# A change to a kernel

A Trainium2 kernel in raw Bass. Each change is traced through the code before it is run; then its result is given, and at the end why.

## The inputs

From the reference program:

~~~python
D_MODEL = 1024
BATCH = 1
SEQ = 256
DEPTH = 2
N_MIXERS = 2
N_ATTN_LAYERS = (DEPTH + 1) // 2
N_SGU_LAYERS = DEPTH // 2
N_HEADS = 16
N_KV_HEADS = 4
HEAD_DIM = 64
Q_PER_KV = N_HEADS // N_KV_HEADS
WINDOW = 128
BLOCK = 128
Q_DIM = N_HEADS * HEAD_DIM
KV_DIM = N_KV_HEADS * HEAD_DIM
QKV_DIM = Q_DIM + 2 * KV_DIM
ALIBI_MAX_BIAS = 8.0
CHUNK = 128
SGU_HALF = 3 * D_MODEL
N_SGU_GROUPS = 8
SGU_GROUP_DIM = SGU_HALF // N_SGU_GROUPS
D_FF = 2816
CONV_WIDTH = 3
EPS = 1e-6
DEPTH_2 = 1
D_SSM = D_MODEL
SSM_HEAD_DIM = 64
SSM_HEADS = D_SSM // SSM_HEAD_DIM
SSM_GROUPS = 2
SSM_STATE = 128
CONV_WIDTH_2 = 5
D_XBC = D_SSM + 2 * SSM_GROUPS * SSM_STATE
ATTN_HEAD_DIM = 64
ATTN_HEADS = D_MODEL // ATTN_HEAD_DIM
ATTN_KV_HEADS = 4
D_ATTN = ATTN_HEADS * ATTN_HEAD_DIM
D_KV = ATTN_KV_HEADS * ATTN_HEAD_DIM
D_MIX = D_SSM + D_ATTN
D_FF_2 = 4 * D_MODEL
IN_SIZES = (D_SSM, D_XBC, 2 * SSM_HEADS, D_ATTN, D_KV, D_KV)
D_IN = sum(IN_SIZES)
_drawn_inputs = setup_inputs
def setup_inputs(seed=0):
    out = dict(first_inputs(seed))
    for name, value in second_inputs(seed + 1).items():
        if name != "x":
            out[name + "_2"] = value
    return out
def setup_inputs(seed=0):
    import zlib
    import numpy as np
    out = dict(_drawn_inputs(seed))
    spreads = {}
    factors = {'sgu_ln_g': 3.365,
     'sgu_ln_b': 8.0,
     'ffn_conv_b': 3.192,
     'conv_b_2': 8.0,
     'd_skip_2': 5.5,
     'ssm_norm_2': 2.898,
     'attn_sink_2': 8.0,
     'norm_mlp_post_2': 3.059}
    for name, (base, spread) in spreads.items():
        noise = np.random.default_rng([zlib.crc32(name.encode()), seed]).standard_normal(out[name].shape)
        drawn = base * np.exp(spread * noise) if base else spread * noise
        out[name] = __import__('jax').numpy.asarray(drawn.astype(out[name].dtype))
    for name, factor in factors.items():
        out[name] = (out[name] * factor).astype(out[name].dtype)
    return out
~~~

## The kernel

This version passes the check below. Parts that the changes do not touch are left out, as marked.

~~~python
import math
from collections import namedtuple
import concourse.bass as bass
import numpy as np
from concourse import mybir
F32 = mybir.dt.float32
F32R = mybir.dt.float32r
ACT = mybir.ActivationFunctionType
ALU = mybir.AluOpType
AX = mybir.AxisListType
P = 128
SEQ = 256
TT = SEQ // P
D = 1024
KT = D // P
EPS = 1e-6
HEADS, KV_HEADS, DH = 16, 4, 64
REP = HEADS // KV_HEADS
# ... lines 19 to 24 left out
FT = 2816 // P
# ... lines 26 to 31 left out
RING = 6
WARM_FIRST, WARM = 2, 4
HELD = 4
UNIT = 1024
# ... lines 36 to 38 left out
N_SGV = N_FFN0 + 3 * FT
# ... lines 40 to 42 left out
N_MIX = N_FFN1 + 3 * FT
# ... lines 44 to 64 left out
def build(nc, w, x_in, cols_in, misc_in, tables_in, rows_in, ws_in, wdt_in, out):
# ... lines 66 to 72 left out
    w_hi = sb("w_hi", [P, RING, UNIT], F32R)
    w_lo = sb("w_lo", [P, RING, UNIT], F32R)
    x = sb("x", [P, TT, D])
    both = sb("both", [P, 2, 2 * KT, SEQ], F32R)
    a_hi, a_lo = both[:, 0], both[:, 1]
# ... lines 78 to 82 left out
    wdt_hi = sb("wdt_hi", [P, KT, 32], F32R)
    wdt_lo = sb("wdt_lo", [P, KT, 32], F32R)
# ... lines 85 to 87 left out
    ps = nc.alloc_psum_tensor("ps", [P, 8, 512], F32)
# ... lines 89 to 100 left out
    raw_loaded = [sem(f"raw_loaded{s}") for s in range(RING)]
    hi_done = sem("hi_done")
    lo_done = sem("lo_done")
    unit_used = sem("unit_used")
# ... lines 105 to 110 left out
    def hi_of(act, n, i=0):
        s = n % RING
        act.wait_ge(raw_loaded[s], 16 * (n // RING + 1) + 16 * i)
        if n >= RING:
            act.wait_ge(unit_used, n - RING + 1 + RING * i)
        act.activation(w_hi[:, s, :], raw[:, s, :], ACT.Copy).then_inc(hi_done, 1)
    def lo_of(dve, n, i=0):
        s = n % RING
        dve.wait_ge(hi_done, n + 1 + RING * i)
        dve.tensor_tensor(w_lo[:, s, :], raw[:, s, :], w_hi[:, s, :].bitcast(F32),
                          ALU.subtract).then_inc(lo_done, 1)
    act_at, dve_at = [0], [0]
    def hi_to(act, n):
        while act_at[0] <= min(n, UNITS - 1):
            hi_of(act, act_at[0])
            act_at[0] += 1
    def lo_to(dve, n):
        while dve_at[0] <= min(n, UNITS - 1):
            lo_of(dve, dve_at[0])
            dve_at[0] += 1
    def three(pe, o, l_hi, l_lo, r_hi, r_lo, first, last):
        pe.matmul(o, l_hi, r_hi, start=first, stop=False)
        pe.matmul(o, l_hi, r_lo, start=False, stop=False)
        return pe.matmul(o, l_lo, r_hi, start=False, stop=last)
    def features(pe, n, o, i=0, pre=None):
        s = n % RING
        pe.wait_ge(lo_done, n + 1 + RING * i)
        for k in range(KT):
            if pre is not None:
                pe.wait_ge(pre.lo, pre.base + k + 1)
            c = slice(k * P, (k + 1) * P)
            mm = three(pe, o, w_hi[:, s, c], w_lo[:, s, c], a_hi[:, k, :], a_lo[:, k, :],
                       k == 0, k == KT - 1)
        mm.then_inc(unit_used, 1)
    def features_apart(pe, n, bank, i=0, pre=None):
        s = n % RING
        pe.wait_ge(lo_done, n + 1 + RING * i)
        for k in range(KT):
            if pre is not None:
                pe.wait_ge(pre.lo, pre.base + k + 1)
            for low in ((False, True), (True, False))[k % 2]:
                if low:
                    mm = pe.matmul(ps[:, bank, 0:SEQ], w_lo[:, s, tile(k)], a_hi[:, k, :], start=False, stop=False)
                else:
# ... lines 155 to 179 stand in the diff
        for k in range(nk):
            if pre is not None:
                pe.wait_ge(pre.lo, pre.base + k0 + k + 1)
            c = slice(k * width, (k + 1) * width)
            for tt in tiles:
                t = slice(tt * P, (tt + 1) * P)
                mm = three(pe, o[tt], a_hi[:, k0 + k, t], a_lo[:, k0 + k, t],
                           w_hi[:, s, c], w_lo[:, s, c], k0 + k == 0, k0 + k == KT - 1)
        if tiles[-1] == TT - 1:
            mm.then_inc(unit_used, 1)
    def accumulate(pe, n, slot, first, last, i=0, tiles=range(TT), cs=range(2)):
        s = n % RING
        if tiles[0] == 0 and cs[0] == 0:
            pe.wait_ge(lo_done, n + 1 + RING * i)
        for tt in tiles:
# ... lines 195 to 200 left out
        if tiles[-1] == TT - 1 and cs[-1] == 1:
            mm.then_inc(unit_used, 1)
        return mm
    pre_sems = signals("pre", "sum mean root inv scaled turned hi lo")
    post_sems = signals("post", "part base term sum root inv added")
    next_sems = signals("next", "sum root inv turned hi lo row row_out")
    Norm = namedtuple("Norm", "n sum mean root inv scaled turned hi lo")
    Pre = namedtuple("Pre", "lo base")
# ... lines 209 to 211 left out
    def turn_pe(pe, q, base=4, tiles=range(KT)):
# ... lines 213 to 219 left out
    def keep_warm(pe, products, bank, *after):
        pe.wait_ge(*after)
# ... lines 222 to 224 left out
        for tt in range(TT):
# ... lines 226 to 253 left out
    def turned(k, base=4):
# ... lines 255 to 257 left out
    def halves_act(act, q, g, base=4, tiles=range(KT), slot=0):
        for k in tiles:
            act.wait_ge(q.turned, KT // 2 * q.n + k // 2 + 1)
            act.activation(a_hi[:, slot + k, :], turned(k, base), ACT.Copy, scale=gain(g, k)).then_inc(q.hi, 1)
    def halves_dve(dve, q, g, base=4, tiles=range(KT), slot=0):
        for k in tiles:
            dve.wait_ge(q.hi, KT * q.n + k // 2 * 2 + 2)
            dve.scalar_tensor_tensor(a_lo[:, slot + k, :], turned(k, base), gain(g, k),
                                     a_hi[:, slot + k, :].bitcast(F32), ALU.mult,
                                     ALU.subtract).then_inc(q.lo, 1)
    def update(n, n_last, power):
        return Update(n, n_last, power, *post_sems, next_sems)
# ... lines 270 to 275 left out
    def factors_dve(dve, u):
        n = sum(v.power > 0 for v in updates[:u.n])
        dve.wait_ge(u.next.inv, TT * u.n)
        r, f = st[:, 14:14 + TT], st[:, FACTOR:FACTOR + TT]
        if u.power == 2:
            dve.tensor_tensor(f, r, r, ALU.mult).then_inc(factor_ready, 1)
        else:
            dve.tensor_copy(f, r).then_inc(factor_ready, 1)
        dve.wait_ge(factor_ready, 2 * n + 1)
        dve.scalar_tensor_tensor(st[:, FACTOR_SQ:FACTOR_SQ + TT], f, 1.0 / D, f, ALU.mult,
                                 ALU.mult).then_inc(factor_ready, 1)
    def factors_there(eng, u):
        if u.power:
            eng.wait_ge(factor_ready, 2 * sum(v.power > 0 for v in updates[:u.n + 1]))
    acc = [ps[:, 2 * tt:2 * tt + 2, :].rearrange("p a b -> p (a b)") for tt in range(TT)]
    def acc_ready(eng, u, tt, h):
        if tt and h:
            eng.wait_ge(unit_used, u.n_last + 1)
        else:
            eng.wait_ge(u.part, 2 * u.n + tt + 1)
    def after(u):
        return Pre(u.next.lo, 2 * KT * u.n + KT)
    def tile(tt):
        return slice(tt * P, (tt + 1) * P)
    def held_pe(pe, u, held, ready, turn_early):
        for tt, cs in ((0, (0, 1)), (1, (0,)), (1, (1,))):
            for n, slot in held:
                if tt == 0:
                    ready(slot)
                mm = accumulate(pe, n, slot, False, n == u.n_last, tiles=(tt,), cs=cs)
                if turn_early and tt and cs[0] and n == held[1][0]:
                    turn_tile_pe(pe, u, 0)
            if not (tt and cs[0]):
                mm.then_inc(u.part, 1)
    def spun(u, tt, k):
        right = (6, 7, 2, 3) if u.n in (0, 2) else (6, 7, 1, 2)
        bank, c = right[k // 2] if tt else 4 + k // 4, k % 2 if tt else k % 4
# ... lines 313 to 320 stand in the diff
    def row_pe(pe, u, bank):
        for tt in range(TT):
            pe.wait_ge(u.next.inv, TT * u.n + tt + 1)
            mm = pe.matmul(ps[:, bank, tile(tt)], st[:, 14 + tt:15 + tt].to_broadcast([P, P]), ident,
                           start=True, stop=True)
        mm.then_inc(u.next.row, 1)
    def row_dve(dve, rows, bank):
        dve.wait_ge(next_sems.row, rows)
        dve.tensor_copy(ROW, ps[:, bank, 0:SEQ]).then_inc(next_sems.row_out, 1)
        dve.wait_ge(next_sems.row_out, rows)
    def square_act(act, u, tt, h=None):
# ... lines 332 to 335 left out
    def root_act(act, u, tt):
        if tt:
            act.wait_ge(u.base, u.n + 1)
# ... lines 339 to 343 left out
    def next_act(act, u, tt):
        act.wait_ge(u.added, 4 * u.n + 2 * tt + 2)
        act.activation(junk[:, :], x[:, tt, :], ACT.Square,
                       accum_out=st[:, 8 + tt:9 + tt]).then_inc(u.next.sum, 1)
        act.wait_ge(u.next.sum, TT * u.n + tt + 1)
        act.activation(st[:, 12 + tt:13 + tt], st[:, 8 + tt:9 + tt], ACT.Sqrt, bias=EPS_COL,
                       scale=1.0 / D).then_inc(u.next.root, 1)
    def hi_tile_act(act, u, tt, g, tiles=range(KT)):
        for k in tiles:
            act.wait_ge(u.next.turned, KT * (TT * u.n + tt) + spun_with(tt, k))
            act.activation(a_hi[:, k, tile(tt)], spun(u, tt, k), ACT.Copy,
                           scale=gain(g, k)).then_inc(u.next.hi, 1)
    def lo_tile_dve(dve, u, tt, g):
        for k in range(KT):
            dve.wait_ge(u.next.hi, KT * (TT * u.n + tt) + spun_with(tt, k))
            dve.scalar_tensor_tensor(a_lo[:, k, tile(tt)], spun(u, tt, k), gain(g, k),
                                     a_hi[:, k, tile(tt)].bitcast(F32), ALU.mult,
                                     ALU.subtract).then_inc(u.next.lo, 1)
    def term_dve(dve, u, tt, h, r):
# ... lines 363 to 365 left out
        if tt and h == 0:
            dve.tensor_scalar(st[:, 24:25], st[:, 22:23], mean_scale(u, tt), EPS, ALU.mult,
                              ALU.add).then_inc(u.base, 1)
# ... lines 369 to 384 left out
    def half(h):
        return slice(h * D // 2, (h + 1) * D // 2)
# ... lines 387 to 417 stand in the diff
        term_dve(dve, u, 1, 0, r)
# ... lines 419 to 431 stand in the diff
            row_dve(dve, rows, 2)
        lo_to(dve, u.n_last + ahead)
    def last_update_act(act, u):
        act.preload_act_table(ACT.Sqrt)
# ... lines 436 to 441 left out
        for tt in range(TT):
# ... lines 443 to 447 left out
    def ffn_sems(name):
        return signals(name, "gate_part gate_summed copied conv gelu part summed product hi lo")
    def f_g(n0, t):
        return n0 + (2 * t if t < 2 else 3 * t - 2 if t < FT - 1 else 3 * t - 3)
    def f_out(n0, t):
        return n0 + (3 * t + 6 if t < FT - 4 else 2 * FT + t)
    def f_slot(t):
        return KT + (t % 2 if t < FT - 2 else t - FT + 4)
    def ffn_in_pe(pe, f, n0, t, i=0):
        if t >= 3:
            pe.wait_ge(f.summed, t - 1 + 2 * i)
        g_bank, u_bank = f_banks(t, i)
# ... lines 460 to 471 stand in the diff
        accumulate(pe, f_out(n0, 0), f_slot(0), True, False)
        ffn_in_pe(pe, f, n0, 3)
        pe.wait_ge(f.lo, 2)
        accumulate(pe, f_out(n0, 1), f_slot(1), False, False)
        with pe.Fori(0, (FT - 6) // 2) as i:
            for t in (4, 5):
                ffn_in_pe(pe, f, n0, t, i)
                pe.wait_ge(f.lo, t - 1 + 2 * i)
                accumulate(pe, f_out(n0, t - 2), f_slot(t), False, False, i)
        ffn_in_pe(pe, f, n0, FT - 2)
        ffn_in_pe(pe, f, n0, FT - 1)
        held = [(f_out(n0, t), f_slot(t)) for t in range(FT - HELD, FT)]
        held_pe(pe, following, held, lambda slot: pe.wait_ge(f.lo, FT - HELD + [s for _, s in held].index(slot) + 1), turn_early)
    def ffn_act_step(act, f, n0, t, i, split):
        b = t % 2
        act.wait_ge(unit_used, f_g(n0, t) + 1 + RING * i)
        if t >= 2:
            act.wait_ge(f.gate_summed, t - 1 + 2 * i)
        act.activation(F_GP[:, b, :], ps[:, f_banks(t, i)[0], SEQ:2 * SEQ], ACT.Copy).then_inc(f.gate_part, 1)
        split(0)
        act.wait_ge(f.conv, 3 * t + 3 + 6 * i)
        if t >= 2:
            act.wait_ge(f.product, t - 1 + 2 * i)
        act.activation(F_GL[:, b, :], F_CV[:, b, :], ACT.Gelu_apprx_tanh).then_inc(f.gelu, 1)
        act.wait_ge(unit_used, f_g(n0, t) + 2 + RING * i)
        if t >= 2:
            act.wait_ge(f.summed, t - 1 + 2 * i)
        act.activation(F_UP[:, b, :], ps[:, f_banks(t, i)[1], SEQ:2 * SEQ], ACT.Copy).then_inc(f.part, 1)
        split(1)
        act.wait_ge(f.product, t + 1 + 2 * i)
        if 2 <= t < FT - 2:
            act.wait_ge(unit_used, f_out(n0, t - 2) + 1 + RING * i)
        act.activation(a_hi[:, f_slot(t), :], F_PR[:, b, :], ACT.Copy).then_inc(f.hi, 1)
        split(2)
    def ffn_dve_step(dve, f, n0, layer, t, i, split):
# ... lines 507 to 529 left out
        dve.tensor_tensor(F_PR[:, b, :], F_GL[:, b, :], F_US[:, b, :], ALU.mult).then_inc(f.product, 1)
        split(1)
        dve.wait_ge(f.hi, t + 1 + 2 * i)
        dve.tensor_tensor(a_lo[:, f_slot(t), :], F_PR[:, b, :], a_hi[:, f_slot(t), :].bitcast(F32),
                          ALU.subtract).then_inc(f.lo, 1)
        split(2)
    def ffn_run(eng, step, half_of, half_to, at, n0):
        half_to(eng, n0 + 5)
        for t in range(2):
            step(t, 0, lambda j, t=t: half_to(eng, n0 + 6 + 2 * t + min(j, 1)))
        for t in range(2, 4):
            step(t, 0, lambda j, t=t: half_to(eng, f_g(n0, t) + 6 + j))
        with eng.Fori(0, (FT - 6) // 2) as i:
            for t in (4, 5):
                step(t, i, lambda j, t=t: half_of(eng, f_g(n0, t) + 6 + j, i))
        at[0] = f_g(n0, FT - 3) + 9
# ... lines 546 to 551 stand in the diff
    A_Q, A_K, A_V = cut(3072, QT, SEQ), cut(5120, KVT, SEQ), cut(5632, TT, KV_HEADS * DH)
    def qk_bank(j):
        return 4 + j % 4 if j else 0
    def qk1_pe(pe, j, pre=None):
        if j >= 4:
            pe.wait_ge(at1.qk, j - 3)
        features(pe, N_QKV1 + j, ps[:, qk_bank(j), 0:SEQ], pre=pre)
# ... lines 559 to 561 left out
    def qk1_dve(dve, j):
        dve.wait_ge(unit_used, N_QKV1 + j + 1)
# ... lines 564 to 568 left out
    def v1_dve(dve):
        dve.wait_ge(unit_used, N_QKV1 + QKT + 2)
        for tt in range(TT):
# ... lines 572 to 576 left out
        at, off = [], 0
# ... lines 578 to 586 left out
    def attn_pe(pe, q, first):
        seen, at, width = attn_plan(first)
        def scores(g, r):
            if g >= 1:
                pe.wait_ge(q.biased, REP * (g - 1) + r + 2)
            for b in range(TT):
                keys = seen[b]
                for half in range(2):
                    rows = slice(DH * half, DH * half + DH)
# ... lines 596 to 610 left out
        def values(h):
            g, r = h // REP, h % REP
            pe.wait_ge(q.copied, h + 2)
            if g >= 2 and r == 0:
                pe.wait_ge(q.lo, g - 1)
# ... lines 616 to 627 left out
    def attn_act(act, q, first):
        seen, at, width = attn_plan(first)
        def exponentials(g, heads=range(REP)):
            if heads[0] == 0:
# ... lines 632 to 634 left out
                act.activation(stq[:, g % 2, 3, :], stq[:, g % 2, 2, :], ACT.Exp).then_inc(q.exp, 1)
# ... lines 636 to 641 left out
        def copy(h):
# ... lines 643 to 645 left out
            act.activation(A_PT[:, h % 4, 0:width], ps[:, 4 + h % 2, 0:width],
                           ACT.Copy).then_inc(q.copied, 1)
        def high(g):
            act.wait_ge(q.out, REP * (g + 1))
            t = (KT if first else 0) + 2 * g
            act.activation(a_hi[:, t:t + 2, :].rearrange("p a b -> p (a b)"), ps[:, 6 + g % 2, :],
                           ACT.Copy).then_inc(q.hi, 1)
        return AttnAct(exponentials, copy, high)
    def attn_normalise(eng, q, first, g, b, done):
        seen, at, width = attn_plan(first)
        s = A_S[:, g % 3, :, at[b]:at[b] + P * len(seen[b])]
        inv = stq[:, g % 2, 6, b * REP:(b + 1) * REP].rearrange("p (r a) -> p r a", a=1)
        eng.wait_ge(q.den, 2 * g + 2)
        eng.tensor_tensor(s, s, inv.to_broadcast([P, REP, P * len(seen[b])]), ALU.mult).then_inc(done, 1)
    def attn_dve(dve, q, first, m_sink):
        seen, at, width = attn_plan(first)
# ... lines 662 to 674 left out
        def stats(g):
# ... lines 676 to 680 left out
            both = sink.rearrange("p (a r) -> p a r", a=1).to_broadcast([P, TT, REP])
            two = lambda k: stat(k).rearrange("p (b r) -> p b r", b=TT)
            dve.tensor_tensor(two(0), two(0), both, ALU.max).then_inc(q.stat, 1)
            dve.wait_ge(q.stat, 3 * g + 1)
            dve.tensor_scalar(stat(1), stat(0), -1.0, None, ALU.mult).then_inc(q.stat, 1)
            dve.tensor_tensor(two(2), both, two(0), ALU.subtract).then_inc(q.stat, 1)
# ... lines 687 to 699 left out
        def low(g):
            dve.wait_ge(q.hi, g + 1)
            t = (KT if first else 0) + 2 * g
            dve.tensor_tensor(a_lo[:, t:t + 2, :].rearrange("p a b -> p (a b)"), ps[:, 6 + g % 2, :],
                              a_hi[:, t:t + 2, :].rearrange("p a b -> p (a b)").bitcast(F32),
                              ALU.subtract).then_inc(q.lo, 1)
        return AttnDve(biased, stats, maxima, divide, low)
    def wo1(pe, k):
        pe.wait_ge(at1.lo, k // 2 + 1)
# ... lines 709 to 711 left out
    def bias1_act(act):
        act.activation(B_ONE, ident, ACT.Copy).then_inc(bias_hi, 1)
        act.wait_ge(row_loaded[0], 16)
        act.activation(B_HI, row[:, 0, :], ACT.Copy).then_inc(bias_hi, 1)
# ... lines 716 to 724 left out
    def attn1_pe(pe):
        at = attn_pe(pe, at1, True)
# ... lines 727 to 779 left out
        held_pe(pe, updates[0], [(N_WO1 + k, KT + k) for k in range(KT - HELD, KT)],
                lambda slot: pe.wait_ge(at1.lo, (slot - KT) // 2 + 1), True)
    def attn1_act(act):
        at = attn_act(act, at1, True)
# ... lines 784 to 819 left out
        at = attn_dve(dve, at1, True, M_SINK1)
# ... lines 821 to 875 left out
    g_sem = signals("sgu", "v u u_part u_summed u_scaled masked rows rows_out stat square root centre vn mixed affine gated product hi lo")
    UB = (7, 0, 3)
    VB = ((0, 3), (4, 5), (1, 2))
    def sgu_v_pe(pe, c, units=range(4), pre=None, tiles=range(TT)):
        if c >= 3:
            pe.wait_ge(g_sem.v, 2 * (c - 2))
        b = VB[c % 3]
        for k in units:
            tokens(pe, N_SGV + 4 * c + k, [ps[:, b[0], :], ps[:, b[1], :]], 2 * k, 2, 512, pre=pre, tiles=tiles)
    def sgu_spatial(pe, j, i=0):
# ... lines 886 to 888 left out
        for c in range(TT):
            g = j // 3
            rhs = G_WS[:, g, :] if isinstance(i, int) else \
                G_WS[:, bass.ds(g + 2 * i, 1), :].rearrange("p a t -> p (a t)")
            mm = pe.matmul(ps[:, 4 + j % 3, c * P:(c + 1) * P], G_VN[:, j % 3, c, :], rhs,
# ... lines 894 to 903 stand in the diff
            mm = pe.matmul(ps[:, 6 + h, :], one, G_WS[:, 4 * h:4 * h + 4, :], start=True, stop=True)
        mm.then_inc(g_sem.rows, 1)
        sgu_v_pe(pe, 2)
        pe.wait_ge(g_sem.rows_out, 1)
        row_pe(pe, u, 6)
        for c in range(3, 6):
            sgu_v_pe(pe, c)
# ... lines 911 to 926 left out
        def out_tile(j, i=0):
            pe.wait_ge(g_sem.lo, j + 1 + 6 * i)
            accumulate(pe, N_SGO + j, s_slot(j), j == 0, j == SGT - 1, i)
        pe.wait_ge(g_sem.lo, 1)
        for tt in range(TT):
# ... lines 932 to 941 left out
        def held_ready(slot):
            j = [s_slot(q) for q in range(SGT - HELD, SGT)].index(slot) + SGT - HELD
            pe.wait_ge(g_sem.lo, j + 1)
# ... lines 945 to 951 left out
    def sgu_act(act):
# ... lines 953 to 963 left out
        for c in range(SGC):
            if c == 2:
                act.wait_ge(g_sem.rows, 1)
                act.activation(G_R.rearrange("p a b -> p (a b)"), ps[:, 6:8, :].rearrange("p a b -> p (a b)"),
                               ACT.Copy).then_inc(g_sem.rows_out, 1)
            hi_to(act, N_SGV + 4 * c + 8)
            for tt in range(TT):
                act.wait_ge(unit_used, N_SGV + 4 * c + 4)
                if c == 0:
                    act.wait_ge(next_sems.inv, TT * updates[1].n + tt + 1)
# ... lines 974 to 979 left out
        def pair(p, i, split):
            for k in range(2):
                m = 2 * p + k
                act.wait_ge(unit_used, N_SGU + m + 1 + 6 * i)
                if m >= 2:
                    act.wait_ge(g_sem.u_summed, m - 1 + 6 * i)
                act.activation(pad[:, k, 2:2 + SEQ], ps[:, UB[m % 3], SEQ:2 * SEQ], ACT.Copy).then_inc(g_sem.u_part, 1)
# ... lines 987 to 989 left out
            act.activation(u, u, ACT.Gelu_apprx_tanh).then_inc(g_sem.u, 1)
# ... lines 991 to 999 left out
        def high(j, i=0):
            act.wait_ge(g_sem.product, j + 1 + 6 * i)
            if 3 <= j < SGT - 1:
                act.wait_ge(unit_used, N_SGO + j - 2 + 6 * i)
            act.activation(a_hi[:, s_slot(j), :], G_PR[:, j % 3, :], ACT.Copy).then_inc(g_sem.hi, 1)
# ... lines 1005 to 1020 left out
        act_at[0] = N_SGO
# ... lines 1022 to 1033 left out
        act_at[0] = N_SGO + 24
# ... lines 1035 to 1040 left out
    def sgu_dve(dve):
# ... lines 1042 to 1093 left out
        def gate(j, i=0):
# ... lines 1095 to 1101 left out
            if j >= 3:
                dve.wait_ge(g_sem.lo, j - 2 + 6 * i)
# ... lines 1104 to 1108 left out
            dve.tensor_tensor(G_PR[:, b, :], G_PR[:, b, :], u, ALU.mult).then_inc(g_sem.product, 1)
        def low(j, i=0):
            dve.wait_ge(g_sem.hi, j + 1 + 6 * i)
            dve.tensor_tensor(a_lo[:, s_slot(j), :], G_PR[:, j % 3, :],
                              a_hi[:, s_slot(j), :].bitcast(F32), ALU.subtract).then_inc(g_sem.lo, 1)
# ... lines 1114 to 1116 left out
        dve_at[0] = N_SGO
# ... lines 1118 to 1133 left out
        dve_at[0] = N_SGO + 24
# ... lines 1135 to 1161 left out
    x_sem = signals("xbc", "copied first conv silu turned moved")
# ... lines 1163 to 1177 left out
    def segment_act(act, j, d):
        act.wait_ge(d_sem.step, 13)
# ... lines 1180 to 1213 left out
        at = x_unit[FILL.index(name)] + 1 if n < 4 else N_SCAN + SCAN_UNITS.index(name)
# ... lines 1215 to 1218 left out
    def z_act(act, c):
        act.wait_ge(unit_used, z_used(c))
        for tt in range(TT):
# ... lines 1222 to 1227 left out
    def query_dve(dve, q, name):
        j = int(name[1:])
        dve.wait_ge(unit_used, query_at(name) + 1)
# ... lines 1231 to 1234 left out
    def mixer_in_pe(pe, u, q):
        def turn(i):
            if i not in turns:
# ... lines 1238 to 1243 stand in the diff
                mm = pe.transpose(ps[:, 6 + n % 2, tt * P:(tt + 1) * P],
                                  xbc_dst(i)[:, tt * P:(tt + 1) * P], ident)
            mm.then_inc(x_sem.turned, 1)
        def v(tt, pre):
# ... lines 1248 to 1264 stand in the diff
                dt_sums_pe(pe)
                products_pe(pe, 0)
            if i == 6:
# ... lines 1268 to 1276 left out
    def scan_turn_pe(pe, i):
        n = turns.index(i)
        pe.wait_ge(x_sem.silu, i + 1)
        pe.wait_ge(x_sem.moved, n - 1)
        for tt in range(TT):
            mm = pe.transpose(ps[:, 6 + n % 2, tt * P:(tt + 1) * P], xbc_dst(i)[:, tt * P:(tt + 1) * P], ident)
        mm.then_inc(x_sem.turned, 1)
    def move_act(act, i):
# ... lines 1285 to 1289 left out
        act.activation(dst, ps[:, 6 + n % 2, 0:SEQ].rearrange("p (a b) -> p a b", a=TT),
                       ACT.Copy).then_inc(x_sem.moved, 1)
    def mixer_in_act(act):
# ... lines 1293 to 1301 left out
            if i >= 2 and X_ORDER[i] < 8 and X_ORDER[i - 2] < 8:
                act.wait_ge(x_sem.turned, turns.index(i - 2) + 1)
            act.activation(xbc_dst(i), S_CV[:, i % 2, :], ACT.Silu).then_inc(x_sem.silu, 1)
# ... lines 1305 to 1310 stand in the diff
            if i >= 1:
                silu(i - 1)
            first_tap(i)
            if i == 0:
                dt_act(act)
            if i == 1:
                dt_log_act(act)
                act.preload_act_table(ACT.Silu)
# ... lines 1319 to 1323 left out
        act.preload_act_table(ACT.Exp)
    def mixer_in_dve(dve, q, u):
        dve.wait_ge(next_sems.inv, TT * (u.n + 1))
        for tt in range(TT):
# ... lines 1328 to 1339 stand in the diff
            dve.wait_ge(unit_used, x_unit[i] + 1)
            if i >= 2:
                dve.wait_ge(x_sem.conv, 4 * i - 4)
                dve.wait_ge(x_sem.first, i - 1)
            dve.tensor_tensor(pad[:, b, 2:2 + SEQ], ps[:, x_bank(i), 0:SEQ], ROW, ALU.mult).then_inc(x_sem.copied, 1)
            if i < XT - 1:
                lo_to(dve, x_unit[i] + 5)
# ... lines 1347 to 1354 left out
            if FILL[i]:
                lo_to(dve, x_unit[i] + 6)
# ... lines 1357 to 1364 left out
    dts = sb("dts", [P, 12, 64])
    ex = sb("ex", [P, 4, HEADS])
    ea = sb("ea", [P, 32])
# ... lines 1368 to 1379 stand in the diff
            mm = pe.transpose(ps[:, 1, SEQ + 32 * tt:SEQ + 32 * (tt + 1)], DT_T[0:32, tt * P:(tt + 1) * P],
                              ident[0:32, 0:32])
# ... lines 1382 to 1388 stand in the diff
        for n, (m, c, d) in enumerate(((gt, 0, 0), (lt, 1, 1), (ge, 0, 1), (le, 1, 0))):
            mm = pe.matmul(ps[:, 1, 128 + 16 * n:144 + 16 * n], m, da[:, c, 16 * d:16 * d + 16],
                           start=True, stop=True)
        mm.then_inc(d_sem.sums, 1)
    def dt_act(act):
        act.wait_ge(d_sem.step, 3)
        act.activation(dts[:, V_E, :], dts[:, V_NEG, :], ACT.Exp).then_inc(d_sem.exp, 1)
        act.activation(ea[:, :], misc[:, M_ALOG:M_ALOG + 32], ACT.Exp).then_inc(d_sem.exp, 1)
        act.preload_act_table(ACT.Ln)
    def dt_log_act(act):
        act.wait_ge(d_sem.step, 4)
        act.activation(dts[:, V_L, :], dts[:, V_U, :], ACT.Ln).then_inc(d_sem.ln, 1)
    def decay_act(act):
        act.wait_ge(d_sem.sums, 1)
        act.activation(ex[:, :, :].rearrange("p a b -> p (a b)"), ps[:, 1, 128:192], ACT.Exp).then_inc(d_sem.decay, 1)
    def dt_dve(dve):
# ... lines 1405 to 1407 left out
        step = [0]
        def then(ins):
            ins.then_inc(d_sem.step, 1)
            step[0] += 1
            dve.wait_ge(d_sem.step, step[0])
        def before():
            dve.wait_ge(d_sem.turned, 1)
# ... lines 1415 to 1418 left out
        def between():
            dve.wait_ge(d_sem.exp, 2)
# ... lines 1421 to 1426 left out
        def behind():
            dve.wait_ge(d_sem.ln, 1)
            then(dve.tensor_tensor(v(V_D), v(V_L), v(V_EQ), ALU.add))
            then(dve.tensor_tensor(v(V_T), v(V_T), v(V_D), ALU.mult))
            then(dve.scalar_tensor_tensor(v(V_DT), v(V_A), 0.0, v(V_T), ALU.max, ALU.add))
            then(dve.scalar_tensor_tensor(two(V_DA), two(V_DT), -1.0, row32(ea, 0), ALU.mult, ALU.mult))
# ... lines 1433 to 1442 left out
    def scan_pool(pool):
        for n in range(4):
            if n == 0:
                pool.wait_ge(x_sem.moved, 6)
            if n == 2:
                pool.wait_ge(x_sem.moved, 10)
# ... lines 1449 to 1453 left out
    def scan_pe(pe):
# ... lines 1455 to 1493 left out
        pe.wait_ge(x_sem.moved, 9)
        z_pe(pe, 4)
        pe.wait_ge(x_sem.moved, 10)
# ... lines 1497 to 1502 left out
        pe.wait_ge(d_sem.decay, 1)
# ... lines 1504 to 1525 left out
    def scan_act(act):
        def exponential(j):
# ... lines 1528 to 1530 left out
            act.activation(S_E[:, j % 2, :], ps[:, 4 + j % 2, :], ACT.Exp).then_inc(s_sem.exp, 1)
        def state_out(k):
# ... lines 1533 to 1535 left out
            act.activation(S_ST[:, k % 2, :], ps[:, STATE_BANK, :], ACT.Copy).then_inc(s_sem.state_out, 1)
# ... lines 1537 to 1575 left out
    def scan_dve(dve):
# ... lines 1577 to 1618 left out
        dve.wait_ge(x_sem.moved, 9)
        dve.wait_ge(d_sem.decay, 1)
# ... lines 1621 to 1661 left out
    def wo2(pe, k):
        if k >= KT:
            pe.wait_ge(at2.lo, (k - KT) // 2 + 1)
        accumulate(pe, N_WO2 + k, (k + KT) % (2 * KT), k == 0, k == 2 * KT - 1)
    def attn2_pe(pe):
        at = attn_pe(pe, at2, False)
# ... lines 1668 to 1685 left out
        pe.wait_ge(mix.lo, KT * mix.n + 4)
# ... lines 1687 to 1691 left out
        pe.wait_ge(mix.lo, KT * (mix.n + 1))
# ... lines 1693 to 1730 left out
        pe.wait_ge(at2.lo, KT // 2)
        held_pe(pe, updates[4], [(N_WO2 + k, k - KT) for k in range(2 * KT - HELD, 2 * KT)], lambda slot: None, True)
    def attn2_act(act):
        at = attn_act(act, at2, False)
# ... lines 1735 to 1784 left out
        at = attn_dve(dve, at2, False, M_SINK2)
# ... lines 1786 to 1833 left out
    m_sem = signals("mlp", "part summed square hi lo")
    def m_up(t):
        return N_MLP + (t if t < 2 else 2 * t - 2 if t < MT - 1 else 2 * t - 3)
    def m_down(t):
        return N_MLP + (2 * t + 3 if t < MT - HELD else MT + t)
# ... lines 1839 to 1845 stand in the diff
                pe.wait_ge(m_sem.summed, t - 2 + 3 * i)
            features_apart(pe, m_up(t), m_bank(t, i), i)
# ... lines 1848 to 1855 stand in the diff
                up(t, i)
                down(t - 2, i)
        up(MT - 2)
        up(MT - 1)
# ... lines 1860 to 1866 stand in the diff
                act.wait_ge(m_sem.summed, t - 2 + 3 * i)
            act.activation(M_PT[:, t % 3, :], ps[:, m_bank(t, i), SEQ:2 * SEQ], ACT.Copy).then_inc(m_sem.part, 1)
            split(0)
            act.wait_ge(m_sem.square, t + 1 + 3 * i)
            if 3 <= t < MT - 1:
# ... lines 1872 to 1879 stand in the diff
                              ALU.add).then_inc(m_sem.summed, 1)
            dve.wait_ge(m_sem.summed, t + 1 + 3 * i)
            dve.scalar_tensor_tensor(M_PR[:, t % 3, :], M_RL[:, t % 3, :], 0.0, M_RL[:, t % 3, :],
                                     ALU.max, ALU.mult).then_inc(m_sem.square, 1)
            split(0)
            dve.wait_ge(m_sem.hi, t + 1 + 3 * i)
# ... lines 1886 to 1895 stand in the diff
        at[0] = UNITS
        for t in range(MT - 2, MT):
            step(t, 0, lambda j: None)
    first, mix = Norm(0, *pre_sems), Norm(1, *pre_sems)
    updates = [update(n, begins - 1, power)
               for n, (begins, power) in enumerate(((N_FFN0, 0), (N_SGV, 1), (N_FFN1, 0), (N_MIX, 1), (N_MLP, 0), (UNITS, 2)))]
# ... lines 1902 to 1905 left out
    with nc.Block() as block:
        @block.sync
        def _(sp):
# ... lines 1909 to 1912 left out
            with sp.Fori(0, UNITS // RING - 1) as i:
                for s in range(RING):
                    sp.wait_ge(lo_done, s + 1 + RING * i)
# ... lines 1916 to 1956 left out
        def _(act):
            act.dma_start(ident, tables_in[:, T_ID:T_ID + P]).then_inc(ident_loaded, 16)
            act.dma_start(cols[:], cols_in).then_inc(cols_loaded, 16)
            act.preload_act_table(ACT.Sqrt)
            norm_act(act, first, lambda tt: x[:, tt, :], lambda tt: (x_loaded[tt], 16), 8)
            hi_to(act, 1)
# ... lines 1963 to 1966 left out
            hi_to(act, 5)
            attn1_act(act)
            act.wait_ge(late_loaded, 64)
# ... lines 1970 to 1988 stand in the diff
            norm_dve(dve, first, 8)
            scale_dve(dve, first, 8, x)
            lo_to(dve, 1)
            dve.wait_ge(cols_loaded, 16)
            halves_dve(dve, first, 0)
            attn1_dve(dve)
# ... lines 1995 to 2017 stand in the diff
            keep_warm(pe, WARM_FIRST, 7, ident_loaded, 16)
            for tt in range(TT):
# ... lines 2020 to 2022 left out
            ffn_pe(pe, ffn[0], N_FFN0, updates[0], updates[1])
            sgu_pe(pe, updates[1])
            ffn_pe(pe, ffn[1], N_FFN1, updates[2], updates[3])
            mixer_in_pe(pe, updates[3], at2)
            scan_pe(pe)
            attn2_pe(pe)
            mlp_pe(pe, updates[4], updates[5])
# ... lines 2030 to 2067 left out
    before = np.where(f > p, p + P - f, FAR)
# ... lines 2069 to 2084 left out
def layouts(v):
# ... lines 2086 to 2089 left out
    up, down = as_features(v["w_up_2"][0]), as_rows(v["w_down_2"][0])
# ... lines 2091 to 2115 left out
    rows = np.stack([v["attn_b_o"][0], v["norm_mix_post"][0], v["norm_ffn_post"][0], v["norm_mix_post"][1],
# ... lines 2117 to 2121 left out
~~~

## The check

Each version is built for the chip and then run in the instruction-level simulator with its race detector on. The run must end, and the outputs must be finite and agree with the reference within bounds. A version can fail by a data race, a semaphore race, a deadlock, NaN or inf, wrong values, a read of memory that it has not written, or a refusal by the build. The simulator fills memory that was never written with NaN and refuses most reads of bytes that still belong to an earlier tile. The race detector takes semaphore waits and drains, with what follows from them, as order. Queue order serves between TensorE's matmuls and transposes, except in the row-tile case below; on another engine it does not order a compute instruction's write after an earlier compute instruction's read, whatever the distance. It also counts as data races, when nothing orders them, two engines on one PSUM bank and 32-partition quadrant, reads included; two matmuls from different row tiles of one tiling mode into one bank and quadrant; and two Pool instructions in which different Q7 cores both read or both write the same 16 partitions, the cores being counted from each operand's start partition. A wait on an engine's compute instruction covers its earlier compute instructions. Most reads of SBUF or PSUM bytes last written under another tensor's name are refused, padding included.

## Change 1, to the kernel above

~~~diff
--- before.py
+++ after.py
@@ -155,25 +155,33 @@
                     mm = pe.matmul(ps[:, bank, :].rearrange("p (h t) -> p h t", h=2), w_hi[:, s, tile(k)],
                                    both[:, :, k, :], start=k == 0, stop=k == KT - 1)
         mm.then_inc(unit_used, 1)
-    def features_tile(pe, n, bank, tt, pre, ks=range(KT)):
-        s = n % RING
-        pe.wait_ge(lo_done, n + 1)
+    def high_tile(pe, n, bank, tt, ks):
+        pe.wait_ge(hi_done, n + 1)
         o = ps[:, bank, :].rearrange("p (h t) -> p h t", h=2)
         for k in ks:
-            pe.wait_ge(pre.lo, pre.base + k + 1)
-            c = slice(k * P, (k + 1) * P)
-            pe.matmul(o[:, :, tile(tt)], w_hi[:, s, c], both[:, :, k, tile(tt)], start=k == 0, stop=False)
-            mm = pe.matmul(o[:, 0, tile(tt)], w_lo[:, s, c], a_hi[:, k, tile(tt)], start=False, stop=k == KT - 1)
-        if tt == TT - 1:
-            mm.then_inc(unit_used, 1)
-    def entry_pe(pe, u, n, banks):
-        early, late = (Pre(u.next.lo, KT * (TT * u.n + tt)) for tt in range(TT))
-        features_tile(pe, n, banks[0], 0, early)
-        features_tile(pe, n + 1, banks[1], 0, early, range(KT // 2))
-        turn_tile_pe(pe, u, 1)
-        features_tile(pe, n + 1, banks[1], 0, early, range(KT // 2, KT))
-        features_tile(pe, n, banks[0], 1, late)
-        features_tile(pe, n + 1, banks[1], 1, late)
+            pe.matmul(o[:, :, tile(tt)], w_hi[:, n % RING, tile(k)], both[:, :, k, tile(tt)], start=k == 0 and tt == 0,
+                      stop=False)
+    def low_pe(pe, n, bank):
+        pe.wait_ge(lo_done, n + 1)
+        for k in range(KT):
+            mm = pe.matmul(ps[:, bank, 0:SEQ], w_lo[:, n % RING, tile(k)], a_hi[:, k, :], start=False, stop=k == KT - 1)
+        mm.then_inc(unit_used, 1)
+    def entry_pe(pe, u, n0, banks):
+        last = len(banks) - 1
+        for k in range(KT):
+            pe.wait_ge(u.next.lo, KT * TT * u.n + k + 1)
+            for j in range(2):
+                high_tile(pe, n0 + j, banks[j], 0, (k,))
+        for j in range(2, last):
+            high_tile(pe, n0 + j, banks[j], 0, range(KT))
+        high_tile(pe, n0 + last, banks[last], 0, range(5))
+        turn_tile_pe(pe, u, 1, range(KT // 2))
+        high_tile(pe, n0 + last, banks[last], 0, range(5, KT))
+        turn_tile_pe(pe, u, 1, range(KT // 2, KT))
+        for k in range(KT):
+            pe.wait_ge(u.next.lo, KT * TT * u.n + KT + k + 1)
+            for j in range(last + 1):
+                high_tile(pe, n0 + j, banks[j], 1, (k,))
     def tokens(pe, n, o, k0, nk, width, i=0, pre=None, tiles=range(TT)):
         s = n % RING
         pe.wait_ge(lo_done, n + 1 + RING * i)
@@ -313,8 +321,8 @@
         return ps[:, bank, c * P:(c + 1) * P]
     def spun_with(tt, k):
         return k // 2 * 2 + 2 if tt else k // 4 * 4 + 4
-    def turn_tile_pe(pe, u, tt):
-        for k in range(KT):
+    def turn_tile_pe(pe, u, tt, ks=range(KT)):
+        for k in ks:
             if k % 4 == 0:
                 pe.wait_ge(u.added, 4 * u.n + 2 * tt + k // 4 + 1)
             pe.transpose(spun(u, tt, k), x[:, tt, k * P:(k + 1) * P], ident).then_inc(u.next.turned, 1)
@@ -387,31 +395,25 @@
     def next_inverse(dve, u, tt):
         dve.wait_ge(u.next.root, TT * u.n + tt + 1)
         dve.reciprocal(st[:, 14 + tt:15 + tt], st[:, 12 + tt:13 + tt]).then_inc(u.next.inv, 1)
-    def update_act(act, u, g, following, early, ahead=RING):
+    def update_act(act, u, g, following, ahead=RING, late=False):
         act.preload_act_table(ACT.Sqrt)
         square_act(act, u, 0)
         root_act(act, u, 0)
         square_act(act, u, 1, 0)
+        hi_to(act, u.n_last + 3)
         hi_tile_act(act, u, 0, g)
         square_act(act, u, 1, 1)
         root_act(act, u, 1)
-        if early:
-            hi_to(act, u.n_last + 3)
-            hi_tile_act(act, u, 1, g)
-            hi_to(act, u.n_last + 4)
-            next_act(act, u, 0)
-        else:
-            next_act(act, u, 0)
-            if ahead == HELD:
-                hi_to(act, u.n_last + 3)
-            hi_tile_act(act, u, 1, g)
-            if ahead == HELD:
-                hi_to(act, u.n_last + 4)
+        hi_to(act, u.n_last + 4)
+        hi_tile_act(act, u, 1, g)
+        if late:
+            return
+        next_act(act, u, 0)
         next_act(act, u, 1)
         if following is not None:
             act.preload_act_table(following)
         hi_to(act, u.n_last + ahead)
-    def update_dve(dve, u, g, r, early, rows=None, ahead=RING):
+    def update_dve(dve, u, g, r, rows=None, ahead=RING, late=False):
         term_dve(dve, u, 0, 0, r)
         term_dve(dve, u, 0, 1, r)
         add_dve(dve, u, 0)
@@ -419,13 +421,11 @@
         lo_tile_dve(dve, u, 0, g)
         term_dve(dve, u, 1, 1, r)
         add_dve(dve, u, 1)
-        if not early:
-            next_inverse(dve, u, 0)
         lo_tile_dve(dve, u, 1, g)
-        if early or ahead == HELD:
-            lo_to(dve, u.n_last + 4)
-        if early:
-            next_inverse(dve, u, 0)
+        lo_to(dve, u.n_last + 4)
+        if late:
+            return
+        next_inverse(dve, u, 0)
         next_inverse(dve, u, 1)
         if rows is not None:
             lo_to(dve, u.n_last + 5)
@@ -460,12 +460,15 @@
         features_apart(pe, f_g(n0, t), g_bank, i)
         features_apart(pe, f_g(n0, t) + 1, u_bank, i)
     def f_banks(t, i):
-        return (0, 1) if t == 0 and isinstance(i, int) else (4 + t % 2, 6 + t % 2)
+        return (0, 1) if t == 0 and isinstance(i, int) else ((6, 7), (5, 4))[t % 2]
     def ffn_pe(pe, f, n0, u, following, turn_early=True):
-        entry_pe(pe, u, n0, f_banks(0, 0))
-        features_apart(pe, f_g(n0, 1), f_banks(1, 0)[0])
+        banks = (*f_banks(0, 0), *f_banks(1, 0))
+        entry_pe(pe, u, n0, banks)
+        low_pe(pe, n0, banks[0])
+        low_pe(pe, n0 + 1, banks[1])
         row_pe(pe, u, 2)
-        features_apart(pe, f_g(n0, 1) + 1, f_banks(1, 0)[1])
+        low_pe(pe, n0 + 2, banks[2])
+        low_pe(pe, n0 + 3, banks[3])
         ffn_in_pe(pe, f, n0, 2)
         pe.wait_ge(next_sems.row_out, f_row[f])
         pe.wait_ge(f.lo, 1)
@@ -546,6 +549,8 @@
         for t in range(FT - 2, FT):
             step(t, 0, lambda j, t=t: half_to(eng, f_g(n0, t) + 6 + min(j, 1)))
     def ffn_act(act, f, n0):
+        hi_to(act, n0 + 5)
+        act.preload_act_table(ACT.Gelu_apprx_tanh)
         ffn_run(act, lambda t, i, s: ffn_act_step(act, f, n0, t, i, s), hi_of, hi_to, act_at, n0)
     def ffn_dve(dve, f, n0, layer):
         ffn_run(dve, lambda t, i, s: ffn_dve_step(dve, f, n0, layer, t, i, s), lo_of, lo_to, dve_at, n0)
@@ -894,10 +899,30 @@
                            start=True, stop=True)
         mm.then_inc(g_sem.mixed, 1)
     def sgu_pe(pe, u):
+        def v_high(k):
+            n, o = N_SGV + k // 2, ps[:, VB[0][0], :]
+            pe.wait_ge(hi_done, n + 1)
+            pe.wait_ge(u.next.lo, 2 * KT * u.n + k + 1)
+            w = w_hi[:, n % RING, k % 2 * 512:k % 2 * 512 + 512]
+            pe.matmul(o, a_hi[:, k, tile(0)], w, start=False, stop=False)
+            pe.matmul(o, a_lo[:, k, tile(0)], w, start=False, stop=False)
+        def v_rest(j):
+            n = N_SGV + j
+            pe.wait_ge(lo_done, n + 1)
+            for k in (2 * j, 2 * j + 1):
+                pe.matmul(ps[:, VB[0][0], :], a_hi[:, k, tile(0)], w_lo[:, n % RING, k % 2 * 512:k % 2 * 512 + 512],
+                          start=False, stop=k == KT - 1)
+            sgu_v_pe(pe, 0, (j,), after(u), (1,))
         sgu_v_pe(pe, 0, range(2), Pre(u.next.lo, 2 * KT * u.n), (0,))
-        turn_tile_pe(pe, u, 1)
+        v_high(4)
+        turn_tile_pe(pe, u, 1, range(KT // 2))
+        v_high(5)
+        turn_tile_pe(pe, u, 1, range(KT // 2, KT))
+        v_high(6)
+        v_high(7)
         sgu_v_pe(pe, 0, range(2), after(u), (1,))
-        sgu_v_pe(pe, 0, range(2, 4), after(u))
+        v_rest(2)
+        v_rest(3)
         sgu_v_pe(pe, 1)
         pe.wait_ge(g_sem.masked, 1)
         for h in range(2):
@@ -1238,6 +1263,8 @@
                 return
             n = turns.index(i)
             pe.wait_ge(x_sem.silu, i + 1)
+            if n == 0:
+                pe.wait_ge(next_sems.row_out, 4)
             if n >= 2:
                 pe.wait_ge(x_sem.moved, n - 1)
             for tt in range(TT):
@@ -1248,17 +1275,19 @@
             for h in range(2):
                 tokens(pe, N_MIX + h, [ps[:, b, 0:256] for b in V_BANKS], 4 * h, 4, 256, pre=pre, tiles=(tt,))
         v(0, Pre(u.next.lo, 2 * KT * u.n))
-        turn_tile_pe(pe, u, 1)
+        dt_pe(pe, u, 0, range(KT // 2))
+        turn_tile_pe(pe, u, 1, range(KT // 2))
+        dt_pe(pe, u, 0, range(KT // 2, KT))
+        turn_tile_pe(pe, u, 1, range(KT // 2, KT))
         v(1, after(u))
-        dt_pe(pe)
+        dt_pe(pe, u, 1)
         for i in range(XT):
             if i >= 2:
                 pe.wait_ge(x_sem.copied, i - 1)
             features(pe, x_unit[i], ps[:, x_bank(i), 0:SEQ])
             if i == 0:
-                row_pe(pe, u, 2)
+                row_pe(pe, u, 6)
                 dt_turn_pe(pe)
-                pe.wait_ge(next_sems.row_out, 4)
             if i >= 2:
                 turn(i - 2)
             if i == 4:
@@ -1305,6 +1334,7 @@
         for i in range(XT):
             if i == 0:
                 dt_move_act(act)
+                act.preload_act_table(ACT.Exp)
             hi_to(act, x_unit[i] + (6 if FILL[i] else 5))
             if i >= 2:
                 move_act(act, i - 2)
@@ -1328,12 +1358,13 @@
             dve.wait_ge(unit_used, N_MIX + 2)
             dve.tensor_scalar(A_V[:, tt, :], ps[:, V_BANKS[tt], 0:256], st[:, 14 + tt:15 + tt], None,
                               ALU.mult).then_inc(q.v, 1)
+        lo_to(dve, N_MIX + 5)
         dt_before, dt_between, dt_behind = dt_dve(dve)
         for i in range(XT):
             if i and FILL[i - 1] in QUERIES:
                 query_dve(dve, q, FILL[i - 1])
             if i == 0:
-                row_dve(dve, 4, 2)
+                row_dve(dve, 4, 6)
                 dt_before()
             c = C_XBC + 6 * X_ORDER[i]
             b = i % 2
@@ -1368,12 +1399,14 @@
     d_sem = signals("dt", "w_hi w_lo product moved turned step exp ln sums decay")
     V_A, V_NEG, V_E, V_U, V_L, V_D, V_EQ, V_D2, V_RD, V_T, V_DT, V_DA = range(12)
     DT_T = cut(2048, SEQ)
-    def dt_pe(pe):
+    def dt_pe(pe, u, tt, ks=range(KT)):
         pe.wait_ge(d_sem.w_lo, 1)
-        for k in range(KT):
-            mm = three(pe, ps[0:32, 1, 0:SEQ], wdt_hi[:, k, :], wdt_lo[:, k, :], a_hi[:, k, :], a_lo[:, k, :],
-                       k == 0, k == KT - 1)
-        mm.then_inc(d_sem.product, 1)
+        for k in ks:
+            pe.wait_ge(u.next.lo, KT * (TT * u.n + tt) + k + 1)
+            mm = three(pe, ps[0:32, 5, tile(tt)], wdt_hi[:, k, :], wdt_lo[:, k, :], a_hi[:, k, tile(tt)],
+                       a_lo[:, k, tile(tt)], k == 0, k == KT - 1)
+        if tt == TT - 1:
+            mm.then_inc(d_sem.product, 1)
     def dt_turn_pe(pe):
         pe.wait_ge(d_sem.moved, 1)
         for tt in range(TT):
@@ -1382,7 +1415,7 @@
         mm.then_inc(d_sem.turned, 1)
     def dt_move_act(act):
         act.wait_ge(d_sem.product, 1)
-        act.activation(DT_T[0:32, :], ps[0:32, 1, 0:SEQ], ACT.Copy).then_inc(d_sem.moved, 1)
+        act.activation(DT_T[0:32, :], ps[0:32, 5, 0:SEQ], ACT.Copy).then_inc(d_sem.moved, 1)
     def dt_sums_pe(pe):
         pe.wait_ge(d_sem.step, 13)
         da = dts[:, V_DA, :].rearrange("p (a b) -> p a b", a=TT)
@@ -1839,7 +1872,7 @@
     def m_slot(t):
         return KT + (t % 3 if t < MT - 1 else 3)
     def m_bank(t, i=0):
-        return 4 + t % 3 if t or not isinstance(i, int) else 0
+        return (6, 5, 4)[t % 3] if t or not isinstance(i, int) else 0
     def mlp_pe(pe, u, following):
         def up(t, i=0):
             if t >= 4:
@@ -1848,8 +1881,10 @@
         def down(t, i=0):
             pe.wait_ge(m_sem.lo, t + 1 + 3 * i)
             accumulate(pe, m_down(t), m_slot(t), t == 0, False, i)
-        entry_pe(pe, u, m_up(0), (m_bank(0), m_bank(1)))
-        up(2)
+        banks = [m_bank(t) for t in range(3)]
+        entry_pe(pe, u, m_up(0), banks)
+        for t in range(3):
+            low_pe(pe, m_up(t), banks[t])
         down(0)
         with pe.Fori(0, (MT - 5) // 3) as i:
             for t in (3, 4, 5):
@@ -1860,7 +1895,7 @@
         held = [(m_down(t), m_slot(t)) for t in range(MT - HELD, MT)]
         held_pe(pe, following, held,
                 lambda slot: pe.wait_ge(m_sem.lo, MT - HELD + [s for _, s in held].index(slot) + 1), False)
-    def mlp_act(act):
+    def mlp_act(act, u):
         def step(t, i, split):
             act.wait_ge(unit_used, m_up(t) + 1 + RING * i)
             if t >= 3:
@@ -1872,8 +1907,11 @@
                 act.wait_ge(unit_used, m_down(t - 3) + 1 + RING * i)
             act.activation(a_hi[:, m_slot(t), :], M_PR[:, t % 3, :], ACT.Copy).then_inc(m_sem.hi, 1)
             split(1)
-        mlp_steps(act, step, hi_of, hi_to, act_at)
-    def mlp_dve(dve):
+        def behind(t):
+            if t < TT:
+                next_act(act, u, t)
+        mlp_steps(act, step, behind, hi_of, hi_to, act_at)
+    def mlp_dve(dve, u):
         def step(t, i, split):
             dve.wait_ge(m_sem.part, t + 1 + 3 * i)
             dve.tensor_tensor(M_RL[:, t % 3, :], ps[:, m_bank(t, i), 0:SEQ], M_PT[:, t % 3, :],
@@ -1886,10 +1924,16 @@
             dve.tensor_tensor(a_lo[:, m_slot(t), :], M_PR[:, t % 3, :], a_hi[:, m_slot(t), :].bitcast(F32),
                               ALU.subtract).then_inc(m_sem.lo, 1)
             split(1)
-        mlp_steps(dve, step, lo_of, lo_to, dve_at)
-    def mlp_steps(eng, step, half_of, half_to, at):
+        def behind(t):
+            if t == 2:
+                next_inverse(dve, u, 0)
+                next_inverse(dve, u, 1)
+                factors_dve(dve, updates[5])
+        mlp_steps(dve, step, behind, lo_of, lo_to, dve_at)
+    def mlp_steps(eng, step, behind, half_of, half_to, at):
         for t in range(3):
             step(t, 0, lambda j, t=t: half_to(eng, N_MLP + 4 + 2 * t + j))
+            behind(t)
         with eng.Fori(0, (MT - 5) // 3) as i:
             for t in (3, 4, 5):
                 step(t, i, lambda j, t=t: half_of(eng, m_up(t) + 6 + j, i))
@@ -1970,19 +2014,19 @@
             act.activation(wdt_hi[:], wdt[:], ACT.Copy).then_inc(d_sem.w_hi, 1)
             hi_to(act, N_FFN0 + 1)
             act.wait_ge(pad_ready, 2)
-            update_act(act, updates[0], 1, ACT.Gelu_apprx_tanh, False, HELD)
+            update_act(act, updates[0], 1, None, HELD)
             ffn_act(act, ffn[0], N_FFN0)
-            update_act(act, updates[1], 2, ACT.Gelu_apprx_tanh, True)
+            update_act(act, updates[1], 2, ACT.Gelu_apprx_tanh)
             sgu_act(act)
-            update_act(act, updates[2], 3, ACT.Gelu_apprx_tanh, False, HELD)
+            update_act(act, updates[2], 3, None, HELD)
             ffn_act(act, ffn[1], N_FFN1)
-            update_act(act, updates[3], 4, ACT.Exp, False)
+            update_act(act, updates[3], 4, None)
             mixer_in_act(act)
             scan_act(act)
             attn2_act(act)
             hi_to(act, N_MLP + 1)
-            update_act(act, updates[4], 5, None, True, HELD)
-            mlp_act(act)
+            update_act(act, updates[4], 5, None, HELD, True)
+            mlp_act(act, updates[4])
             last_update_act(act, updates[5])
         @block.vector
         def _(dve):
@@ -1995,23 +2039,22 @@
             dve.wait_ge(d_sem.w_hi, 1)
             dve.tensor_tensor(wdt_lo[:], wdt[:], wdt_hi[:].bitcast(F32), ALU.subtract).then_inc(d_sem.w_lo, 1)
             lo_to(dve, N_FFN0 + 1)
-            update_dve(dve, updates[0], 1, 1, False, 1, HELD)
+            update_dve(dve, updates[0], 1, 1, 1, HELD)
             dve.wait_ge(pad_ready, 2)
             factors_dve(dve, updates[1])
             ffn_dve(dve, ffn[0], N_FFN0, 0)
-            update_dve(dve, updates[1], 2, 2, True)
+            update_dve(dve, updates[1], 2, 2)
             sgu_dve(dve)
-            update_dve(dve, updates[2], 3, 3, False, 3, HELD)
+            update_dve(dve, updates[2], 3, 3, 3, HELD)
             factors_dve(dve, updates[3])
             ffn_dve(dve, ffn[1], N_FFN1, 1)
-            update_dve(dve, updates[3], 4, 4, False)
+            update_dve(dve, updates[3], 4, 4, None, HELD)
             mixer_in_dve(dve, at2, updates[3])
             scan_dve(dve)
             attn2_dve(dve)
             lo_to(dve, N_MLP + 1)
-            update_dve(dve, updates[4], 5, 5, True, None, HELD)
-            factors_dve(dve, updates[5])
-            mlp_dve(dve)
+            update_dve(dve, updates[4], 5, 5, None, HELD, True)
+            mlp_dve(dve, updates[4])
             last_update_dve(dve, updates[5], 6)
         @block.tensor
         def _(pe):
~~~

### Trace

1. Diff in order.
   - `features_tile` becomes `high_tile` (waits `hi_done`, starts only at k=0, tt=0) plus `low_pe` (w_lo terms, `unit_used`). `entry_pe` takes 3 or 4 banks.
   - `turn_tile_pe` gains `ks`.
   - `update_act`/`update_dve` drop `early`, move `hi_to`/`lo_to`, and gain `late`.
   - `f_banks` becomes (6,7)/(5,4), and `ffn_pe` uses four entry banks.
   - `ffn_act` gains `hi_to` and a preload.
   - `sgu_pe` gains `v_high` and `v_rest` on bank 0.
   - The mixer moves dt to bank 5 per tile, moves its row to bank 6, and moves the `row_out` wait.
   - `m_bank` becomes (6,5,4)[t%3]. The mlp entry uses three banks, and `next_act`, `next_inverse` and `factors_dve` move into mlp steps.
   - Callers follow.

2. Does `high_tile` accumulate correctly with one start? At tt=0, k=0, `start=True` clears the bank's bits and writes columns 0-127 and 256-383. At tt=1 the columns 128-255 and 384-511 have clear bits, so the first matmul overwrites and k=1..7 add. The Trainium skill's PSUM page gives this rule: a start clears the whole bank, and without it a clear bit means overwrite. `low_pe` then adds over columns 0-255, all of them written. The sum is complete.

3. Is the weight half ready, and can it deadlock? For ffn, n0 = n_last+1. `high_tile(n0+3, ...)` needs `hi_done` at n0+4. ACT runs `hi_to(act, u.n_last + 4)` before `hi_tile_act(act, u, 1, g)`, so it needs no turned tile 1. Unit n0+3 waits `unit_used` n0-2, reached when the second held unit finishes, and tile 0's transposes stand behind that on PE. `root_act(u,1)` needs `u.base`, set by `term_dve(1,0)`, which DVE issues before `lo_tile_dve(0)`. No cycle appears.

4. ffn entry banks are `(0,1)+(5,4)`. `spun` for tile 0 uses bank 4 for k=0..3 and bank 5 for k=4..7; tile 1 for u.n 0 and 2 uses 6,7,2,3. The k loop writes only banks 0 and 1 (j=0,1). Banks 5 and 4 are first written by `for j in range(2, last)` and the `last` call, after the loop has waited `u.next.lo` at base+8, meaning DVE has read all of tile 0's transposes and ACT before it. Banks 0 and 1 are tile 0's accumulator, read before `added` and hence before `lo`. Clean.

5. ffn steps: t=2 uses (6,7) without a `summed` wait. Tile 1's reads of 6 and 7 ended at lo base+16, which entry waited for. t=3 uses (5,4) and waits `summed` 2, covering t=1. Trip t=4 waits `summed` 3, covering t=2. The last, t=21, uses (5,4); `held_pe` waits `f.lo` up to 22 before the next tile 0 is turned into 4 and 5. Rows in bank 2 are released by `row_out` before `accumulate`.

6. sgu: `v_high(4)` uses unit N_SGV+2, columns 0:512, `start=False`, on bank 0, whose k=0 product had the start. `v_rest(2)` adds the a_hi*w_lo terms for k=4,5, and `v_rest(3)` ends k=7. Tile 1 goes to bank 3 by `sgu_v_pe(..., (j,), after(u), (1,))`, which also increments `unit_used` in unit order. Turned tile 1 lies in 6,7,1,2, disjoint from 0 and 3. `v_high(6)` needs `hi_done` N_SGV+4, given by `hi_to(n_last+4)`. It holds.

7. Mixer: dt at tile 0 writes bank 5 after `v(0)` has waited all eight lo values, so the transposes there are consumed. Tile 1's start clears bits of the finished tile 0 columns, but not their data. ACT reads bank 5 in `dt_move_act` after `product`, and `dt_turn_pe` waits `moved`. `V_BANKS` and `x_bank` are left out, so their overlap with bank 5 cannot be settled here. Row bank 6 is followed by `turn` with n=0, which now waits `row_out` 4. `lo_to(N_MIX+5)` meets ACT's `hi_to(n_last+6)`.

8. mlp: `banks = [m_bank(t) for t in range(3)]` gives (0, 5, 4); m_up(0..2) are N_MLP, +1, +2. `last` is 2. Does the k loop keep off live transposes here as it does in ffn? It runs `for j in range(2): high_tile(pe, n0 + j, banks[j], 0, (k,))`, so j=1 writes bank 5, not bank 1.

9. Who is reading bank 5 then? `spun(u,0,k)` = `4 + k // 4`, so tiles 4..7 of tile 0 sit in bank 5. They were turned early inside attn2's `held_pe(..., True)`. At k=0 PE waits only `u.next.lo` >= 16*4+1 = 65. That value means DVE finished `lo_tile_dve` for k=0. DVE's wait there was `next.hi` >= 64+4, so ACT has finished hi k=0..3. Nothing says that ACT has read k=4..7, or that DVE has done its four later reads at k=4..7.

10. Does another wait hold PE back? `high_tile` waits `hi_done` n+1 for N_MLP+1, and `hi_to(act, N_MLP + 1)` runs before the update. The k=0 matmul for j=1 writes bank 5 columns 0-127 and 256-383 with start. Those columns hold the transposes of k=4 and k=6 (c = k%4 = 0 and 2). DVE's read of `spun(u,0,4)` waits only for `next.hi` 72, which PE does not gate. So the PE write is unordered with those DVE reads, and on the same bank and quadrant. The previous entry ran all eight lo waits on bank 0 before touching `banks[1]`; that order is gone.

11. The remaining places: `behind(0)` and `behind(1)` run `next_act`, which waits `added`; `behind(2)` takes the inverses from `next.root`, and `factors_dve` waits `next.inv` 10. No waiting cycle shows. `m_bank(2)`=4 is written only after the k loop, and is safe.

12. Weighing: steps 2 to 6 close, and step 7 leaves only unseen banks. Step 9's fault is present on every run: PE's write to bank 5 has no order against DVE's reads of tiles 4..7. Overwritten transposes would also give wrong values, but the detector should meet the unordered accesses first. The forecast is a PSUM data race in the mlp entry.

Verdict before the run: it fails with a data race (chance of passing: 4 in 100).

### Result

The version failed with a data race.

~~~text
PsumBankConflict: PSUM bank conflict (core 0): PE WRITE(ps) and the earlier Activation READ(ps) both use PSUM bank 5, partitions 0-31, and nothing orders them: the earlier instruction is Activation instruction #988 and engine PE is only synchronized with Activation instructions through #984.
Prior Instruction I-2167 : ACT Activation wait:S[next_turned]>=72 out=[dt.float32r@both_set+1792:[[8192, 128], [1, 128]]] in=[dt.float32@ps_set+2944:[[4096, 128], [1, 128]], 0, dt.float32@cols_set+47:[[370, 128], [1, 1]], 0] func=ActivationFunctionType.Copy  update:S[next_hi]++1
Current Instruction I-8893 :  PE Matmult wait:S[hi_done]>=274 out=[dt.float32@ps_set+2560:[[4096, 128], [256, 2], [1, 128]]] in=[dt.float32r@both_set:[[8192, 128], [4096, 2], [1, 128]], dt.float32r@w_hi_set+3072:[[6144, 128], [1, 128]]] start_tensor_calc=True stop_tensor_calc=False tile_size=(128, 128) tile_position=(0, 0) 
~~~

## Trying a fix

Steps 8 to 10 found this fault. PE's I-8893 starts at element 2560, bank 5, with `banks[1]` of the mlp entry. Activation's I-2167 reads element 2944, `spun` tile 7, and raises `next_hi` to 72, while the k=0 gate of 65 covers only tiles 0 to 3.

~~~diff
--- before.py
+++ after.py
@@ -169,9 +169,10 @@
     def entry_pe(pe, u, n0, banks):
         last = len(banks) - 1
+        begun = sum(b < 4 for b in banks)
         for k in range(KT):
             pe.wait_ge(u.next.lo, KT * TT * u.n + k + 1)
-            for j in range(2):
+            for j in range(begun):
                 high_tile(pe, n0 + j, banks[j], 0, (k,))
-        for j in range(2, last):
+        for j in range(begun, last):
             high_tile(pe, n0 + j, banks[j], 0, range(KT))
         high_tile(pe, n0 + last, banks[last], 0, range(5))
~~~

For mlp `begun` is 1, so the loop over k writes bank 0 alone; banks 5 and 4 follow all eight lo waits, which cover every read of tile 0's transposes. For ffn it stays 2. The sums and the order of `unit_used` stay as they are, and no new wait is added. The remaining risk is a fault that the first one hid: left-out mixer banks beside bank 5, or buffers that the moved `next_act` touches inside the mlp steps. Chance of passing: 84 in 100.

The patched version passed the check.

The run confirms that the bank 5 write now comes after tile 0's transposes have been read, and that the check finds no second fault; the patched version was not run on a chip. It cures the fault. It gives up one overlap: in the mlp entry, unit `N_MLP + 1` no longer starts between the per-tile waits. The ffn entries keep their pairing on banks 0 and 1. The left-out mixer banks and buffers named as risks raised nothing.

## Why change 1 failed

The deciding rule is that two engines on one PSUM bank and 32-partition quadrant need an order, at whatever columns; the check counts it, and the PSUM page of the Trainium skill gives it for the chip. Before the change, `features_tile` ran all eight `pre.lo` waits on `banks[0]` before it touched `banks[1]`.

A chip is exposed too: an overlap raises `PSUM_COLLISION`, and an early PE write can destroy transposes k=4 and k=6 before they are read.

The trace in hindsight. Steps 8 to 10 decided it: bank 5 as `banks[1]`, the wait of 65, and only k=0..3 covered. Steps 10 and 12 stress DVE's reads, while the message names an ACT read, which step 9 had also left uncovered. Step 7 rested on left-out lines: `V_BANKS` and `x_bank` are not printed. The patched version keeps dt in bank 5, and the check raises no conflict there. Its pass likewise clears, for the simulator, the ffn, sgu and moved mlp statistics that steps 3 to 6 and 11 closed.

To carry over. When a loop over k is interleaved across several output banks, check for each bank written at the first k whether the waits that come before that write cover every other engine's earlier accesses to that bank in the same quadrants. A shared helper needs this check for each caller's bank list.
